# A change to a kernel

A Trainium2 kernel in raw Bass. Each change is traced through the code before it is run; then its result is given, and at the end why.

## The inputs

From the reference program:

~~~python
D_MODEL = 1024
BATCH = 1
SEQ = 256
DEPTH = 2
N_META = 16
DEEPNORM_ALPHA = (2 * DEPTH) ** 0.25
DEEPNORM_BETA = (8 * DEPTH) ** -0.25
LN_EPS = 1e-5
RG_WIDTH = 1344
RG_BLOCKS = 8
RG_BLOCK_W = RG_WIDTH // RG_BLOCKS
RG_CONV_W = 4
RG_C = 8.0
GLA_HEADS = 4
GLA_DK = D_MODEL // 2 // GLA_HEADS
GLA_DV = D_MODEL // GLA_HEADS
GLA_QK = GLA_HEADS * GLA_DK
GLA_VD = GLA_HEADS * GLA_DV
GLA_RANK = 16
GLA_TAU = 16.0
GLA_CHUNK = 64
GLA_PAD = (-N_META) % GLA_CHUNK
D_FF = 3584
N_EXPERTS = 8
TOP_K = 2
N_REC = (DEPTH + 1) // 2
N_GLA = DEPTH // 2
DEPTH_2 = 1
CHUNK = 64
Q_BLOCK = 128
EPS = 1e-6
MLA_HEADS = 8
MLA_NOPE = 64
MLA_ROPE = 32
MLA_QK = MLA_NOPE + MLA_ROPE
MLA_V = 64
MLA_Q_LORA = 384
MLA_KV_LORA = 256
ROPE_THETA = 10000.0
DIFF_HEADS = 4
DIFF_HEAD_DIM = 64
DIFF_V = 2 * DIFF_HEAD_DIM
REL_BUCKETS = 32
REL_MAX_DIST = 128
MIX_WIDTH = MLA_HEADS * MLA_V + DIFF_HEADS * DIFF_V
IN_WIDTH = sum(IN_WIDTHS)
IN_SPLITS = np.cumsum(IN_WIDTHS)[:-1].tolist()
N_GROUPS = 4
def setup_inputs(seed=0):
    out = dict(first_inputs(seed))
    for name, value in second_inputs(seed + 1).items():
        if name != "x":
            out[name + "_2"] = value
    return out
def setup_inputs(seed=0):
    import zlib
    import numpy as np
    out = dict(_drawn_inputs(seed))
    spreads = {}
    factors = {'rg_b_gates': 8.0,
     'gla_b_gate': 3.771,
     'gla_norm_g': 8.0,
     'b_ada_2': 2.726,
     'norm1_g_2': 6.603,
     'mla_cq_g_2': 8.0,
     'mla_ckv_g_2': 8.0,
     'mla_q_g_2': 8.0,
     'mla_k_g_2': 8.0,
     'diff_q_g_2': 8.0,
     'diff_k_g_2': 8.0,
     'lambda_q1_2': 8.0,
     'lambda_k1_2': 7.549,
     'lambda_q2_2': 8.0,
     'lambda_k2_2': 5.703,
     'diff_subln_g_2': 4.345,
     'norm2_g_2': 2.77,
     'b_rg_2': 7.099,
     'b_re_2': 8.0}
    for name, (base, spread) in spreads.items():
        noise = np.random.default_rng([zlib.crc32(name.encode()), seed]).standard_normal(out[name].shape)
        drawn = base * np.exp(spread * noise) if base else spread * noise
        out[name] = __import__('jax').numpy.asarray(drawn.astype(out[name].dtype))
    for name, factor in factors.items():
        out[name] = (out[name] * factor).astype(out[name].dtype)
    return out
~~~

## The kernel

This version passes the check below. Parts that the changes do not touch are left out, as marked.

~~~python
from contextlib import ExitStack
import math
import numpy as np
import concourse.bass as bass
from concourse import mybir
F32 = mybir.dt.float32
F32R = mybir.dt.float32r
I32 = mybir.dt.int32
U32 = mybir.dt.uint32
ALU = mybir.AluOpType
ACT = mybir.ActivationFunctionType
AX = mybir.AxisListType
# ... lines 13 to 15 left out
T = 272
CW = 2048
NRAW, NSPL = 4, 3
# ... lines 19 to 27 left out
TILES = [(2, 16, 0), (0, 128, 16), (1, 128, 144)]
XTILES = [(0, 128, 16), (1, 128, 144)]
QTILES = [(0, 128, 0), (1, 128, 128)]
C_ID, C_CM, C_SM, C_AM, C_IF, C_UP, C_IO, C_END = 0, 128, 256, 528, 912, 928, 1056, 1312
# ... lines 32 to 49 left out
    def up(self, *keys, by=1):
        self.n += by
        for key in keys:
            self.value[key] = self.n
        return by
    def label(self, key):
        self.value[key] = self.n
    def at(self, *key):
        return 1 if Sig.counting else self.value[key]
# ... lines 59 to 64 left out
    def take(self, e, *key):
        while self.back[self.turn] is None:
            self.turn = (self.turn + 1) % 8
        i = self.turn
        self.turn = (i + 1) % 8
        for sig, *mark in self.back[i]:
            e.wait_ge(sig.s, sig.at(*mark))
        self.back[i] = None
        assert not Sig.counting or key not in self.of, key
        self.of[key] = i
        return self.ps[i]
    def give(self, key, *backs):
        self.back[self.of[key]] = backs
# ... lines 78 to 89 left out
    def __init__(self, raw, hi, lo, pe, name=""):
        self.raw, self.hi, self.lo, self.pe, self.name = raw, hi, lo, pe, name
        self.chunks, self.split, self.index, self.stop, self.kept = [], [], {}, None, set()
    def add(self, key, rows, n, pieces, split=True, zero=False, keep=False):
        i = len(self.chunks)
        if keep:
            self.kept.add(i)
        if split:
            self.split.append(i)
        self.index[key] = i
        self.chunks.append((key, rows, n, pieces, len(self.split) - 1 if split else None, zero))
# ... lines 101 to 103 left out
def build(nc, d, out):
    ctx = ExitStack()
    sem = lambda name: ctx.enter_context(nc.semaphore(name))
    sb = lambda name, shape, dt=F32: ctx.enter_context(nc.sbuf_tensor(name, shape, dt))
    pe, act, dve, pool = (Sig(sem(f"s_{n}_done")) for n in ("pe", "act", "dve", "pool"))
    bank = Banks([ctx.enter_context(nc.psum_tensor(f"ps{i}", [128, 512], F32)) for i in range(8)])
# ... lines 110 to 112 left out
    M = Stream([Sig(sem(f"s_raw{i}_in")) for i in range(NRAW)], Sig(sem("s_hi")), Sig(sem("s_lo")), pe)
    cst = sb("cst", [128, C_END])
    with ExitStack() as own:
        right = lambda name, shape, dt=F32: own.enter_context(nc.sbuf_tensor(name, shape, dt, side="right"))
        xh = right("xh", [128, 8, T], F32R)
        xl = right("xl", [128, 8, T], F32R)
        raw = right("raw", [128, NRAW, CW])
# ... lines 120 to 123 left out
    right = lambda name, shape, dt=F32: ctx.enter_context(nc.sbuf_tensor(name, shape, dt, side="right"))
# ... lines 125 to 146 left out
    def by_rows(w, o, m, n):
        return lambda s: [(s.rearrange("p (k n) -> p k n", k=m), w[:, o:o + n].rearrange("(k p) n -> p k n", p=128))]
    def by_blocks(w, j, p):
        return lambda s: [(s.rearrange("p (i n) -> p i n", i=2), w[2 * p * j:2 * p * j + 2 * p, :].rearrange("(i p) n -> p i n", p=p))]
    w_rg, w_ro, w_gl, w_i2 = d["rg_w_in"][0], d["rg_w_out"][0], d["gla_w_in"][0], d["w_in_2"][0]
# ... lines 152 to 165 left out
    for j in range(6):
        M.add(("xr", j), 128, 8 * 224, by_rows(w_rg, 1344 + 224 * j, 8, 224))
    for j in range(4):
        M.add(("gt", j), 112, 2 * 3 * 336, gate_pieces(j), zero=True)
    for j in range(6):
        M.add(("gb", j), 128, 8 * 224, by_rows(w_rg, 224 * j, 8, 224))
    plan_ada(2)
    for j in range(6):
        M.add(("ro", j), 112, CW, by_blocks(w_ro, j, 112), keep=True)
    for j in range(14):
        M.add(("ffn", "g", j), 128, CW, by_rows(d["ffn_w_in"][0], 256 * j, 8, 256))
        M.add(("ffn", "u", j), 128, CW, by_rows(d["ffn_w_in"][0], 3584 + 256 * j, 8, 256))
        plan_ada(2 if j == 0 else 1 if j in FFN_ADA else 0)
# ... lines 179 to 194 stand in the diff
    def moe_order(ne, F):
        if F > 512:
            return [(x, e_) for e_ in range(ne) for x in "ud"]
        return [("u", 0)] + [y for e_ in range(ne) for y in [("u", e_ + 1)] * (e_ + 1 < ne) + [("d", e_)]]
    def plan_first(S, key):
        w_in, w_out = d["moe_w_in"][0], d["moe_w_out"][0]
        def chunk(x, u, nm, gi, j):
            if nm == "d":
                part = lambda v: w_out[bass.ds(v, 1), 256 * j:256 * j + 256, :].rearrange("e (p k) n -> p (e k) n", p=128)
                m = 2
            else:
                o, n = GROUPS[gi]
                o, m = o + (3584 if nm == "u" else 0), 1
                part = lambda v: w_in[bass.ds(v, 1), 128 * j:128 * j + 128, o:o + n].rearrange("e (k p) n -> p (e k) n", p=128)
            w = CW if nm == "d" else n
            pieces = lambda s, v: [(s[:, 0:w].rearrange("p (k n) -> p k n", k=m), part(v))]
            S.add((key, x, nm, gi, j, u), 128, w, pieces, split=False)
        for x in range(NP1):
            steps = [(nm, gi, j) for gi in range(len(GROUPS)) for nm in "gu" for j in range(8)]
# ... lines 214 to 255 left out
    main.pe, main.act, main.dve, main.S, main.bank = pe, act, dve, R1, bank
    second = Main()
    second.pe, second.act, second.dve, second.S, second.bank = pe, act, dve, R2, bank
    ROUNDS1, ROUNDS2 = ("m1b", "m1c", "m1d"), ("m2b", "m2c", "m2d")
    again1, again2 = Again("m1", NRING1, plan_first, ROUNDS1), Again("m2", NRING, plan_pairs, ROUNDS2)
    at = [0]
# ... lines 262 to 266 left out
    def ph(name, shape, dt=F32):
        return phase_ctx[0].enter_context(nc.sbuf_tensor(f"{name}_{at[0]}", shape, dt))
# ... lines 269 to 277 left out
    I = ph("I", [112, 12, T])
# ... lines 279 to 284 left out
    bgr = ph("bgr", [4, 128])
    ngb = ph("ngb", [128, 1024])
    bgT = ph("bgT", [128, 4])
    zT = ph("zT", [16, T])
# ... lines 289 to 294 left out
    kot = ph("kot", [128, 3, 512])
    vt = ph("vt", [128, 3, 1024])
    rt = ph("rt", [128, 2, 1024])
# ... lines 298 to 303 stand in the diff
    bias = sb("bias", [128, 4, 384])
    pf = sb("pf", [128, 2])
    w1 = dict(hh=ph("hh", [128, 2, 1024]), ahm=ph("ahm", [128, 28, 128]),
# ... lines 307 to 316 left out
    more1 = ph("more1", [128, NMORE1, CW])
# ... lines 318 to 362 left out
    def mm3(e, o, lh, ll, rh, rl, start, stop):
        e.matmul(o, lh, rh, start=start, stop=False)
        e.matmul(o, lh, rl, start=False, stop=False)
        return e.matmul(o, ll, rh, start=False, stop=stop)
    def weights(e, S, key):
        i = S.index[key]
        _, rows, n, _, s, _ = S.chunks[i]
        if s is None:
            e.wait_ge(S.raw[i % NRAW].s, S.raw[i % NRAW].at(i))
            return raw[0:rows, i % NRAW, 0:n]
        e.wait_ge(S.lo.s, S.lo.at(s))
        return whi[0:rows, s % NSPL, 0:n], wlo[0:rows, s % NSPL, 0:n]
    def used(S, key):
        return ("used", S.index[key])
    def split_hi(e, S, s):
        if s >= (len(S.split) if S.stop is None else S.stop):
            return
        i = S.split[s]
        _, rows, n, _, _, _ = S.chunks[i]
        e.wait_ge(S.raw[i % NRAW].s, S.raw[i % NRAW].at(i))
        if s >= NSPL:
            e.wait_ge(S.pe.s, S.pe.at("used", S.split[s - NSPL]))
        e.activation(whi[0:rows, s % NSPL, 0:n], raw[0:rows, i % NRAW, 0:n], ACT.Copy).then_inc(S.hi.s, S.hi.up((s,)))
    def split_half(e, S, s, half):
# ... lines 387 to 389 left out
        ins = e.tensor_tensor(wlo[:, s % NSPL, a], raw[:, i % NRAW, a], whi[:, s % NSPL, a].bitcast(F32), ALU.subtract)
        if half:
            ins.then_inc(S.lo.s, S.lo.up((s,)))
        else:
            ins.then_inc(dve.s, dve.up())
    def split_lo(e, S, s):
        if s >= (len(S.split) if S.stop is None else S.stop):
            return
        i = S.split[s]
        _, rows, n, _, _, _ = S.chunks[i]
        e.wait_ge(S.hi.s, S.hi.at(s))
        e.tensor_tensor(wlo[0:rows, s % NSPL, 0:n], raw[0:rows, i % NRAW, 0:n], whi[0:rows, s % NSPL, 0:n].bitcast(F32),
                        ALU.subtract).then_inc(S.lo.s, S.lo.up((s,)))
    def load_chunks(e, S, begin, end):
        for i in range(begin, end):
# ... lines 405 to 408 left out
            if i >= NRAW:
                p = S.chunks[i - NRAW][4]
                if p is None or i - NRAW in S.kept:
                    e.wait_ge(S.pe.s, S.pe.at("used", i - NRAW))
                else:
                    e.wait_ge(S.lo.s, S.lo.at(p))
# ... lines 415 to 417 left out
            for dst, src in pieces(slot):
                e.dma_start(dst, src).then_inc(S.raw[k].s, S.raw[k].up((i,), by=16))
# ... lines 420 to 426 left out
    def act_turn(e, key, tiles, nk, hi, gain=None, begin=0):
        c0, c1 = min(c for _, _, c in tiles), max(c + n for _, n, c in tiles)
        for k in range(begin, nk):
            p, o = bank(key, k)[:, c0:c1], hi[:, k, c0:c1]
            e.wait_ge(pe.s, pe.at(key, "T", k))
            if gain is not None and gain(k) is not None:
                e.activation(o, p, ACT.Copy, scale=gain(k)).then_inc(act.s, act.up((key, "hi", k)))
            else:
                e.activation(o, p, ACT.Copy).then_inc(act.s, act.up((key, "hi", k)))
    def dve_turn(e, key, tiles, nk, hi, lo, gain=None, begin=0):
        c0, c1 = min(c for _, _, c in tiles), max(c + n for _, n, c in tiles)
        for k in range(begin, nk):
            p, oh, ol = bank(key, k)[:, c0:c1], hi[:, k, c0:c1], lo[:, k, c0:c1]
            e.wait_ge(act.s, act.at(key, "hi", k))
            if gain is not None and gain(k) is not None:
                e.scalar_tensor_tensor(ol, p, gain(k), oh.bitcast(F32), ALU.mult, ALU.subtract).then_inc(dve.s, dve.up((key, "lo", k)))
            else:
                e.tensor_tensor(ol, p, oh.bitcast(F32), ALU.subtract).then_inc(dve.s, dve.up((key, "lo", k)))
    NTMP = 4
    def act_shift_turn(e, key, tiles, hi, gain, shift, tmp):
        c0, c1 = min(c for _, _, c in tiles), max(c + n for _, n, c in tiles)
        for k in (1, 3, 5, 7):
            x = tmp[:, k % NTMP, 0:c1 - c0]
            e.wait_ge(pe.s, pe.at(key, "T", k))
            if k >= NTMP:
                e.wait_ge(dve.s, dve.at(key, "lo", k - NTMP))
            e.activation(x, bank(key, k)[:, c0:c1], ACT.Identity, bias=shift(k), scale=gain(k)).then_inc(act.s, act.up((key, "x", k)))
            for j in (k - 1, k):
                sig = act if j % 2 else dve
                e.wait_ge(sig.s, sig.at(key, "x", j))
                e.activation(hi[:, j, c0:c1], tmp[:, j % NTMP, 0:c1 - c0], ACT.Copy).then_inc(act.s, act.up((key, "hi", j)))
    def dve_shift_turn(e, key, tiles, hi, lo, gain, shift, tmp):
        c0, c1 = min(c for _, _, c in tiles), max(c + n for _, n, c in tiles)
        def whole(k):
            e.wait_ge(pe.s, pe.at(key, "T", k))
            if k >= NTMP:
                e.wait_ge(dve.s, dve.at(key, "lo", k - NTMP))
            e.tensor_scalar(tmp[:, k % NTMP, 0:c1 - c0], bank(key, k)[:, c0:c1], gain(k), shift(k), ALU.mult, ALU.add).then_inc(
                dve.s, dve.up((key, "x", k)))
        def low(k):
            e.wait_ge(act.s, act.at(key, "hi", k))
            e.tensor_tensor(lo[:, k, c0:c1], tmp[:, k % NTMP, 0:c1 - c0], hi[:, k, c0:c1].bitcast(F32), ALU.subtract).then_inc(
# ... lines 469 to 489 left out
        for key in keys:
# ... lines 491 to 494 left out
    def pe_ada(e, j):
# ... lines 496 to 504 left out
        ins.then_inc(pe.s, pe.up(("ada", g), used(M, ("ada", j))))
        if r == 3:
            bank.give(("ada", g), (act, "ada_row", g))
    def act_ada(e, g):
# ... lines 509 to 511 left out
        e.activation(ada_row[g % 2], bank("ada", g)[:, 0:256], ACT.Copy).then_inc(act.s, act.up(("ada_row", g)))
# ... lines 513 to 533 left out
    def pe_last_two(e, key, acc, front, wkeys, x, meta, tiles=XTILES):
# ... lines 535 to 540 left out
        for t, n, cc in tiles:
            for m in range(4):
                wh, wl = w[m // 2]
# ... lines 544 to 546 left out
            ins.then_inc(pe.s, pe.up((key, "tile", t), *(used(M, k) for k in wkeys)))
# ... lines 548 to 554 left out
        for i, tiles in enumerate(groups):
# ... lines 556 to 602 left out
    def pe_turn_tiles(e, key, norm, tiles, nk, ahead, back=None):
# ... lines 604 to 644 left out
    def sp_setup(e):
        e.dma_start(cst[:, 0:C_CM], d["consts"][:, 0:C_CM]).then_inc(landed["ident"].s, landed["ident"].up(("all",), by=16))
# ... lines 647 to 649 left out
    def pool_setup(e):
# ... lines 651 to 665 left out
        e.dma_start(cst[:, C_CM:], d["consts"][:, C_CM:]).then_inc(landed["cst"].s, landed["cst"].up(("all",), by=16))
        for j in range(4):
            i = M.index["gt", j]
            p = M.chunks[i - NRAW][4]
            if p is None:
                e.wait_ge(pe.s, pe.at("used", i - NRAW))
            else:
                e.wait_ge(M.lo.s, M.lo.at(p))
# ... lines 674 to 678 left out
    def pe_spin_apart(e, key, n, width=512):
# ... lines 680 to 699 left out
    def act_setup(e):
        act_turn(e, "x0", TILES, 5, xh)
        e.wait_ge(M.raw[0].s, M.raw[0].at(0))
        for key, a in XR0:
# ... lines 704 to 712 left out
        e.activation(silp[:, :, 0:1], silc.unsqueeze(2), ACT.Silu).then_inc(act.s, act.up(("silc",)))
    def dve_setup(e):
# ... lines 715 to 717 left out
        for key, a in XR0:
            e.wait_ge(M.hi.s, M.hi.at(*key))
            e.tensor_tensor(wlo[:, 0, a], raw[:, 0, a], whi[:, 0, a].bitcast(F32), ALU.subtract).then_inc(M.lo.s, M.lo.up(key))
# ... lines 721 to 730 left out
    def pe_rg_in(e, key, back):
        for j in range(6):
            if (key, j) == ("xr", 0):
                e.wait_ge(M.lo.s, M.lo.at("first"))
                wh, wl = (a[:, 0, 0:1792].rearrange("p (k n) -> p k n", k=8) for a in (whi, wlo))
            else:
                wh, wl = (w.rearrange("p (k n) -> p k n", k=8) for w in weights(e, M, (key, j)))
            for i in range(2):
                m = 2 * j + i
                p = bank.take(e, key, m)[0:112, 0:T]
                for k in range(8):
                    if key == "xr" and m == 0:
                        if k == 4:
                            e.wait_ge(M.lo.s, M.lo.at(0))
                        e.wait_ge(dve.s, dve.at("x0", "lo", k))
                    ins = mm3(e, p, wh[:, k, 112 * i:112 * i + 112], wl[:, k, 112 * i:112 * i + 112], xh[:, k, :], xl[:, k, :],
                              k == 0, k == 7)
                ins.then_inc(pe.s, pe.up((key, m), used(M, (key, j))) if i else pe.up((key, m)))
# ... lines 749 to 751 left out
    def pe_rg(e):
        pe_rg_in(e, "xr", "conv")
        for j in range(4):
            wh, wl = (w.rearrange("p (g k n) -> p g k n", g=2, k=3) for w in weights(e, M, ("gt", j)))
            e.wait_ge(dve.s, dve.at("xc", 3 * j + 2))
            for mt in range(3):
                for g in range(2):
# ... lines 759 to 763 left out
                    ins.then_inc(pe.s, pe.up(("gt", 3 * j + mt, g), used(M, ("gt", j))))
# ... lines 765 to 770 left out
        for j in range(4):
            wh, wl = (w.rearrange("p (i n) -> p i n", i=2) for w in weights(e, M, ("ro", j)))
# ... lines 773 to 780 left out
            ins.then_inc(pe.s, pe.up(used(M, ("ro", j))))
# ... lines 782 to 787 left out
    def act_rg(e):
        s = NSPL
        def behind(m):
            e.wait_ge(dve.s, dve.at("conv", m))
            e.activation(xch[:, m, :], X2[:, m, :], ACT.Copy).then_inc(act.s, act.up(("xc", m)))
        for m in range(12):
# ... lines 794 to 800 left out
            e.activation(X1[:, m, 3:275], p, ACT.Copy).then_inc(act.s, act.up())
# ... lines 802 to 834 left out
        def high(j):
            for m in range(3 * j, 3 * j + 3):
                e.wait_ge(dve.s, dve.at("ym", m))
                e.activation(xch[:, m, :], I[:, m, :], ACT.Copy).then_inc(act.s, act.up(("yh", m)))
# ... lines 839 to 972 left out
    def pe_ffn(e):
        e.wait_ge(landed["cst"].s, landed["cst"].at("all"))
        for j in range(14):
            for nm in "gu":
                wh, wl = (w.rearrange("p (k n) -> p k n", k=8) for w in weights(e, M, ("ffn", nm, j)))
                for i in range(2):
                    p = bank.take(e, "f" + nm, 2 * j + i)[:, 0:T]
                    for k in range(8):
                        if j == 0 and nm == "g" and i == 0:
                            e.wait_ge(dve.s, dve.at("x1", "lo", k))
                        ins = mm3(e, p, wh[:, k, 128 * i:128 * i + 128], wl[:, k, 128 * i:128 * i + 128], xh[:, k, :], xl[:, k, :],
                                  k == 0, k == 7)
                    ins.then_inc(pe.s, pe.up(("f" + nm, 2 * j + i), used(M, ("ffn", nm, j))) if i else pe.up(("f" + nm, 2 * j)))
# ... lines 986 to 997 left out
        for j in range(12):
            wh, wl = (w.rearrange("p (i n) -> p i n", i=2) for w in weights(e, M, ("ffn", "d", j)))
# ... lines 1000 to 1007 left out
            ins.then_inc(pe.s, pe.up(used(M, ("ffn", "d", j))))
# ... lines 1009 to 1012 left out
        pe_turn_tiles(e, "x2", "ln1", TILES, 8, 6)
        pe.label(("end_ffn",))
    def act_ffn(e, s):
        e.wait_ge(pe.s, pe.at("end_rg"))
        e.wait_ge(dve.s, dve.at("end_rg"))
        for j in range(14):
# ... lines 1019 to 1021 left out
            for f in (2 * j, 2 * j + 1):
# ... lines 1023 to 1026 left out
                e.activation(g, bank("fg", f)[:, 0:T], ACT.Silu).then_inc(act.s, act.up(("fg", f)))
                e.wait_ge(dve.s, dve.at("fu", f))
                e.activation(fah[:, f, :], g, ACT.Copy).then_inc(act.s, act.up(("fa", f)))
# ... lines 1030 to 1039 left out
    def dve_ffn(e, s):
# ... lines 1041 to 1059 left out
        for j in range(13):
            split_lo(e, M, s)
            s += 1
        dve_ln_tiles(e, "ln1", (TILES[:2], TILES[2:]))
        split_lo(e, M, s)
        s += 1
        dve_shift_turn(e, "x2", TILES, xh, xl, ln_gain(8), ln_shift(8), ln_tmp)
# ... lines 1067 to 1070 left out
    on = vt
    def pool_gla(e):
        e.wait_ge(pe.s, pe.at("ln1", "tile", 1))
        e.dma_start(bgr[:, :], d["gla_b_gate"][0].rearrange("(a n) -> a n", a=4)).then_inc(landed["bgr"].s, landed["bgr"].up(("all",), by=16))
        e.dma_start(ngb[:, :], d["gla_norm_g"][0].rearrange("(a h) n -> a (h n)", a=1).partition_broadcast(128)).then_inc(
            landed["ngb"].s, landed["ngb"].up(("all",), by=16))
        e.wait_ge(pe.s, pe.at("end_ffn"))
        e.dma_start(wgu, d["gla_w_gate_up"][0]).then_inc(landed["wgu"].s, landed["wgu"].up(("all",), by=16))
# ... lines 1079 to 1084 stand in the diff
            m = 2 * j + i
            p = bank.take(e, key, m)[:, 0:T]
            for k in range(8):
                ins = mm3(e, p, wh[:, k, 128 * i:128 * i + 128], wl[:, k, 128 * i:128 * i + 128], xh[:, k, :], xl[:, k, :], k == 0, k == 7)
            ins.then_inc(pe.s, pe.up((key, m), used(M, (key, j))) if i else pe.up((key, m)))
            bank.give((key, m), (dve, key, m))
    def pe_tokm(e, key, j, tiles, n, tx=None):
        wh, wl = (w.rearrange("p (k n) -> p k n", k=8) for w in weights(e, M, (key, j)))
        for t, nt, cc in tiles:
            p = bank.take(e, key, j, t)[0:nt, 0:n]
            for k in range(8):
                if tx is not None and t == tiles[0][0]:
                    e.wait_ge(dve.s, dve.at(tx, "lo", k))
                ins = mm3(e, p, xh[:, k, cc:cc + nt], xl[:, k, cc:cc + nt], wh[:, k, :], wl[:, k, :], k == 0, k == 7)
            ins.then_inc(pe.s, pe.up((key, j, t), used(M, (key, j))))
            bank.give((key, j, t), (act, key, j, t))
    def pe_rows_out(e, key, acc, tiles, tx, chunks):
        for j in range(chunks):
            wh, wl = (w.rearrange("p (i n) -> p i n", i=2) for w in weights(e, M, (key, j)))
            for i in range(2):
                k = 2 * j + i
                e.wait_ge(dve.s, dve.at(tx, "lo", k))
                for t, n, cc in tiles:
                    for q in range(2):
# ... lines 1109 to 1135 stand in the diff
        pe_ada_columns(e, 2)
        pe_chan(e, "gq", 0)
        pe_chan(e, "gq", 1)
# ... lines 1139 to 1145 stand in the diff
            p = bank.take(e, "ko", t)
            for hh in range(4):
                ins = e.transpose(p[0:n, 128 * hh:128 * hh + 128], E4[:, hh, cc:cc + n], idn)
# ... lines 1149 to 1151 left out
        for t, n, cc in XTILES:
            p = bank.take(e, "sc", t)
            for hh in range(4):
                ins = e.matmul(p[:, 128 * hh:128 * hh + 128], E2[:, hh, cc:cc + 128], E1[:, hh, cc:cc + 128], start=True, stop=True)
# ... lines 1156 to 1166 stand in the diff
                p = bank.take(e, "kv", ch, pr)
                for hh in (2 * pr, 2 * pr + 1):
                    ins = e.matmul(p[:, 256 * (hh % 2):256 * (hh % 2) + 256], kot[p0:p0 + n, t, 128 * hh:128 * hh + 128],
                                   vt[p0:p0 + n, t, 256 * hh:256 * hh + 256], start=True, stop=True)
                ins.then_inc(pe.s, pe.up(("kv", ch, pr)))
                bank.give(("kv", ch, pr), (dve, "S", ch, pr))
        for t, n, cc in XTILES:
            e.wait_ge(dve.s, dve.at("S", 2 * t + 1, 1))
            for pr in range(2):
                p = bank.take(e, "o", t, pr)
                for hh in (2 * pr, 2 * pr + 1):
                    o = slice(256 * (hh % 2), 256 * (hh % 2) + 256)
                    e.matmul(p[:, o], sc[:, t, 128 * hh:128 * hh + 128], vt[:, t, 256 * hh:256 * hh + 256], start=True, stop=False)
# ... lines 1180 to 1184 left out
        pe_tokm(e, "gr", 3, XTILES, 256)
# ... lines 1186 to 1188 left out
        def turn(k, t):
            if t == 0:
                p[k] = bank.take(e, "x3", k)
            return e.transpose(p[k][:, XTILES[t][2]:XTILES[t][2] + 128], on[:, t, 128 * k:128 * k + 128], idn)
# ... lines 1193 to 1196 left out
        for k in range(8):
# ... lines 1198 to 1200 left out
            bank.give(("x3", k), (dve, "x3", "lo", k))
        acc = {(t, q): bank.take(e, "ln2", t, q) for t, _, _ in XTILES for q in range(2)}
        pe_rows_out(e, "go", acc, XTILES, "x3", 2)
        pe_ada(e, 18)
        pe_last_two(e, "ln2", acc, None, [("go", 2), ("go", 3)],
                    lambda m, cc, n: (xh[:, 4 + m, cc:cc + n], xl[:, 4 + m, cc:cc + n]), [])
        for j in range(19, 23):
            pe_ada(e, j)
        pe_ada_columns(e, 4)
# ... lines 1210 to 1220 stand in the diff
        e.activation(fl(E1), fl(E1), ACT.Ln, bias=1.0).then_inc(act.s, act.up(("ln1p",)))
        split_hi(e, M, s)
        s += 1
# ... lines 1224 to 1227 left out
        e.activation(fl(E1), fl(lg), ACT.Exp, scale=1.0 / 16).then_inc(act.s, act.up(("E1",)))
        e.activation(fl(E3), fl(bb), ACT.Exp, scale=1.0 / 16).then_inc(act.s, act.up(("E3",)))
        for j in range(4):
# ... lines 1231 to 1237 stand in the diff
                    e.activation(kot[0:n, t, :], bank("ko", t)[0:n, :], ACT.Copy).then_inc(act.s, act.up(("ko", t)))
                for t, n, _ in tiles:
                    if t == tiles[-1][0] and (key, j) != ("gr", 2):
                        split_hi(e, M, s)
                        s += 1
                    e.wait_ge(pe.s, pe.at(key, j, t))
                    e.activation(dst[0:n, t, 256 * j:256 * j + 256], bank(key, j, t)[0:n, 0:256], f).then_inc(act.s, act.up((key, j, t)))
        split_hi(e, M, s)
        s += 1
        for t, n, _ in XTILES:
            e.wait_ge(pe.s, pe.at("gr", 3, t))
            e.activation(rt[0:n, t, 768:1024], bank("gr", 3, t)[0:n, 0:256], ACT.Silu).then_inc(act.s, act.up(("gr", 3, t)))
        split_hi(e, M, s)
        s += 1
        act_turn(e, "x3", XTILES, 8, xh)
        split_hi(e, M, s)
        s += 1
        act_ln_tiles(e, "ln2", XTILES[:1], lambda: act_ada(e, 4))
        act_router_turn(e, "x4", ln_gain(16), ln_shift(16))
        act.label(("end_gla",))
        return s
# ... lines 1259 to 1275 stand in the diff
        for hh in range(4):
            e.tensor_tensor_scan(bb[:, hh, :], cst[:, C_SM:C_SM + T], lg[:, hh, :], 0.0, ALU.mult, ALU.add).then_inc(dve.s, dve.up())
        e.wait_ge(dve.s, dve.n)
# ... lines 1279 to 1289 left out
        split_lo(e, M, s)
        s += 1
        for j in range(2):
            for m in (2 * j, 2 * j + 1):
                p = bank("gk", m)[:, 0:T]
                e.wait_ge(pe.s, pe.at("gk", m))
# ... lines 1296 to 1298 left out
                e.tensor_tensor(E4[:, m, :], p, E4[:, m, :], ALU.mult).then_inc(dve.s, dve.up(("gk", m)))
        split_lo(e, M, s)
# ... lines 1301 to 1305 left out
        for j in range(2):
            for m in (2 * j, 2 * j + 1):
                p, f = bank("gq", m)[:, 0:T], 128.0 ** -0.5
                e.wait_ge(pe.s, pe.at("gq", m))
                e.scalar_tensor_tensor(E1[:, m, :], p, f, E1[:, m, :], ALU.mult, ALU.mult).then_inc(dve.s, dve.up())
                e.scalar_tensor_tensor(E3[:, m, :], p, f, E3[:, m, :], ALU.mult, ALU.mult).then_inc(dve.s, dve.up(("gq", m)))
            for _ in range(1 + j):
# ... lines 1313 to 1318 stand in the diff
            for hh in range(4):
                e.copy_predicated(sc[:, t, 128 * hh:128 * hh + 128], cst[:, C_CM:C_CM + 128].bitcast(U32),
                                  bank("sc", t)[:, 128 * hh:128 * hh + 128]).then_inc(dve.s, dve.up(("sc", t)))
        dve_ada(e, 3)
# ... lines 1323 to 1328 stand in the diff
                if ch and pr == 0:
                    e.wait_ge(dve.s, dve.n)
                for hh in (2 * pr, 2 * pr + 1):
                    o, a = Sst[:, ch, 256 * hh:256 * hh + 256], bank("kv", ch, pr)[:, 256 * (hh % 2):256 * (hh % 2) + 256]
                    if ch == 0:
                        e.tensor_copy(o, a).then_inc(dve.s, dve.up(("S", ch, pr)))
# ... lines 1335 to 1337 left out
        e.wait_ge(act.s, act.at("gr", 2, 1))
        e.wait_ge(landed["ngb"].s, landed["ngb"].at("all"))
        for t in range(2):
            e.tensor_tensor(rt[:, t, 0:768], rt[:, t, 0:768], ngb[:, 0:768], ALU.mult).then_inc(dve.s, dve.up())
        split_lo(e, M, s)
        s += 1
        for t in range(2):
            z = slice(4 * t, 4 * t + 4)
# ... lines 1346 to 1359 left out
            e.wait_ge(act.s, act.at("gr", 3, t))
            e.tensor_tensor(rt[:, t, 768:1024], rt[:, t, 768:1024], ngb[:, 768:1024], ALU.mult).then_inc(dve.s, dve.up())
            e.wait_ge(dve.s, dve.n)
            e.tensor_tensor(on[:, t, :], on[:, t, :], rt[:, t, :], ALU.mult).then_inc(dve.s, dve.up(("og", t)))
# ... lines 1364 to 1381 left out
        up = cst[:, C_UP:C_UP + 128]
        e.matmul(p[:, 0:ne], up, masks[:, 0, 0:ne], start=True, stop=True)
        e.matmul(p[:, 16:16 + ne], up, masks[:, 1, 0:ne], start=True, stop=False)
        ins = e.matmul(p[:, 16:16 + ne], one[:, :], masks[:, 0, 0:ne], start=False, stop=True)
# ... lines 1386 to 1412 left out
    def load_ring(e, C, slots, main):
        for i, (_, _, _, pieces, _, _) in enumerate(C.S.chunks):
# ... lines 1415 to 1420 left out
            for dst, src in pieces(slot):
                e.dma_start(dst, src).then_inc(C.S.raw[i % len(slots)].s, C.S.raw[i % len(slots)].up((i,), by=16))
    def load_first(e, C, main):
        place = {}
        for i, ((key, x, _, _, _, u), _, _, pieces, _, _) in enumerate(C.S.chunks):
# ... lines 1426 to 1436 left out
            for dst, src in pieces(slot, place[key, s]):
                e.dma_start(dst, src).then_inc(C.S.raw[i % NRING1].s, C.S.raw[i % NRING1].up((i,), by=16))
    def pair_weights(e, C, slots, key, m):
        both = []
        for u in range(2):
            i = C.S.index[(*key, u)]
            n = C.S.chunks[i][2]
            e.wait_ge(C.S.raw[i % len(slots)].s, C.S.raw[i % len(slots)].at(i))
# ... lines 1445 to 1450 left out
        key, rank, back, number, many = (srt[:, i, :] for i in range(5))
# ... lines 1452 to 1491 left out
    def pe_first(e, C, key, w, extra=None):
# ... lines 1493 to 1580 left out
        def up(x, before):
            for i in range(4):
                e.wait_ge(C.act.s, C.act.at(key, "part", x, i))
            a = xg1[:, x % 2]
            step = 0
            for gi, (o, n) in enumerate(GROUPS):
                for nm in "gu":
                    ps_, po = [], None
                    for j in range(8):
                        both = pair_weights(e, C, SLOTS1, (key, x, nm, gi, j), 1)
                        for what in ("mo", "om")[j % 2]:
                            if what == "o":
                                po = po or bk.take(e, key, nm + "o", x, gi)
                                for c in range(4):
                                    ins = e.matmul(po[32 * c:32 * c + 32, 0:n // 4], a[:, j, 128:160], quarter(both[0][:, 0, :], n, c),
                                                   start=j == 0, stop=j == 7)
                                continue
                            for b in range(n // 512):
                                if j == 0:
                                    ps_.append(bk.take(e, key, nm, x, gi, b))
                                for v in range(2):
                                    ins = e.matmul(ps_[b][64 * v:64 * v + 64, :], a[:, j, 64 * v:64 * v + 64],
                                                   both[v][:, 0, 512 * b:512 * b + 512], start=j == 0, stop=j == 7)
                        ins.then_inc(C.pe.s, C.pe.up(*pair_used(C, (key, x, nm, gi, j)), (key, nm, x, gi)))
                        step += 1
                        if step == 2 and before >= 0:
                            scatter(before)
                        if x + 1 < NP1 and step == 10:
                            choose_sel(x + 1)
                        if x + 1 < NP1 and 11 <= step < 15:
                            part(x + 1, step - 11)
                        if gi and nm == "g" and j == 0:
                            turn(x, gi - 1)
                        if extra is not None:
                            extra(e, x, step)
                    for b in range(n // 512):
                        bk.give((key, nm, x, gi, b), (C.act, key, "silu", x, gi, b) if nm == "g" else (C.dve, key, "mul", x, gi, b))
                    bk.give((key, nm + "o", x, gi), (C.act, key, "siluo", x, gi) if nm == "g" else (C.dve, key, "mulo", x, gi))
# ... lines 1619 to 1653 left out
    def act_first(e, C, key, w, extra=None):
        bk = C.bank
        def choose_sel(x):
# ... lines 1657 to 1660 left out
            e.activation(w["selT"][:, x % 2].rearrange("p t n -> p (t n)"), bk(key, "sel", x)[:, :], ACT.Copy).then_inc(
                C.act.s, C.act.up((key, "selT", x)))
            e.wait_ge(C.pe.s, C.pe.at(key, "sel", x))
            e.activation(w["gs"][:, x % 2, :], bk(key, "gs", x)[:, 0:2], ACT.Copy).then_inc(C.act.s, C.act.up((key, "gs", x)))
        def part(x, i):
            e.wait_ge(C.pe.s, C.pe.at(key, "part", x, i))
            e.activation(xg1[:, x % 2, 2 * i:2 * i + 2, :], bk(key, "part", x, i)[:, 0:320].rearrange("p (k n) -> p k n", k=2),
                         ACT.Copy).then_inc(C.act.s, C.act.up((key, "part", x, i)))
        def turn(x, gi):
# ... lines 1670 to 1673 left out
            for b in range(n // 512):
                e.wait_ge(C.pe.s, C.pe.at(key, "turn", x, gi, b))
                e.activation(w["ahm"][:, f + 4 * b:f + 4 * b + 4, :].rearrange("p k n -> p (k n)"), bk(key, "turn", x, gi, b)[:, :],
                             ACT.Copy).then_inc(C.act.s, C.act.up((key, "ah", x, gi, b)))
# ... lines 1678 to 1680 left out
            e.activation(v.rearrange("p (c i) n -> p i c n", i=4) if n == 2048 else v.rearrange("p (i c) n -> p i c n", c=4),
                         bk(key, "turno", x, gi)[:, 0:128 * m].rearrange("p (i c n) -> p i c n", i=m, c=4),
                         ACT.Copy).then_inc(C.act.s, C.act.up((key, "aho", x, gi)))
        def up(x):
            step = 0
            for gi, (o, n) in enumerate(GROUPS):
                for nm in "gu":
                    for j in range(8):
                        step += 1
                        if x + 1 < NP1 and step == 10:
                            choose_sel(x + 1)
                        if x + 1 < NP1 and 11 <= step < 15:
                            part(x + 1, step - 11)
                        if gi and nm == "g" and j == 0:
                            turn(x, gi - 1)
                        if extra is not None:
                            extra(e, x, step)
                    if nm == "g":
                        e.wait_ge(C.pe.s, C.pe.at(key, "g", x, gi))
                        for b in range(n // 512):
                            if gi or x:
                                y_, g_ = (x, gi - 1) if gi else (x - 1, 1)
                                e.wait_ge(C.pe.s, C.pe.at(key, "turno", y_, g_))
                            e.activation(w["sgm"][:, b, :], bk(key, "g", x, gi, b)[:, :], ACT.Silu).then_inc(
                                C.act.s, C.act.up((key, "silu", x, gi, b)))
                        e.activation(w["sgo"][:, 0:n // 4], bk(key, "go", x, gi)[:, 0:n // 4], ACT.Silu).then_inc(
                            C.act.s, C.act.up((key, "siluo", x, gi)))
# ... lines 1708 to 1724 left out
    def dve_first(e, C, key, w, r, extra=None, between=None):
# ... lines 1726 to 1747 left out
        def up(x):
            step = 0
            for gi, (o, n) in enumerate(GROUPS):
                for nm in "gu":
                    for j in range(8):
                        step += 1
                        if step == 2 and x:
                            gather_out(x - 1)
                        if extra is not None:
                            extra(e, x, step)
                e.wait_ge(C.pe.s, C.pe.at(key, "u", x, gi))
                for b in range(n // 512):
                    g = w["sgm"][:, b, :]
                    e.wait_ge(C.act.s, C.act.at(key, "silu", x, gi, b))
                    e.tensor_tensor(g, g, bk(key, "u", x, gi, b)[:, :], ALU.mult).then_inc(C.dve.s, C.dve.up((key, "mul", x, gi, b)))
                g = w["sgo"][:, 0:n // 4]
                e.wait_ge(C.act.s, C.act.at(key, "siluo", x, gi))
                e.tensor_tensor(g, g, bk(key, "uo", x, gi)[:, 0:n // 4], ALU.mult).then_inc(C.dve.s, C.dve.up((key, "mulo", x, gi)))
            choose(x + 2)
# ... lines 1767 to 1788 left out
        for r, key in enumerate(ROUNDS1):
# ... lines 1790 to 1809 left out
    def load_flag(engine, n, key, when=None):
# ... lines 1811 to 1832 left out
    def act_moe_copy(e, key, hh, src, ts=(0, 1)):
# ... lines 1834 to 1943 left out
        for nm in ("pos0", "pos1", "posr", "relb"):
            e.wait_ge(landed[nm].s, landed[nm].at("all"))
        e.tensor_copy(pf[:, :], pi[:, :]).then_inc(dve.s, dve.up(("pf",)))
        for dst, src in ((i2, pkb), (j2, pi)):
# ... lines 1948 to 1984 left out
    def pe_pairs(e, C, key, w, extra=None):
# ... lines 1986 to 2027 left out
        def up(x, before):
            e.wait_ge(C.act.s, C.act.at(key, "part", x, 1))
            u = 128 * (x % 2)
            step = 0
            for nm in "gu":
                p = bk.take(e, key, nm, x)
                for kh in range(2):
                    both = pair_weights(e, C, SLOTS, (key, x, nm, kh), 4)
                    for k in range(4):
                        kk_ = 4 * kh + k
                        for v in range(2):
                            ins = e.matmul(p[64 * v:64 * v + 64, :], xg[:, kk_, u + 64 * v:u + 64 * v + 64], both[v][:, k, :],
                                           start=kk_ == 0, stop=kk_ == 7)
                    ins.then_inc(C.pe.s, C.pe.up(*pair_used(C, (key, x, nm, kh)), (key, nm, x)))
                    step += 1
                    if step == 1 and x + 1 < NP:
                        choose_sel(x + 1)
                    if step == 2 and before >= 0:
                        scatter(before)
                    if step in (2, 3) and x + 1 < NP:
                        part(x + 1, step - 2)
                    if extra is not None:
                        extra(e, x, step)
                bk.give((key, nm, x), (C.act, key, "silu", x) if nm == "g" else (C.dve, key, "mul", x))
# ... lines 2052 to 2081 left out
    def act_pairs(e, C, key, w, extra=None):
# ... lines 2083 to 2105 left out
        def up(x):
            for step in range(1, 5):
                if step == 1 and x + 1 < NP:
                    choose_sel(x + 1)
                if step == 2:
                    e.wait_ge(C.pe.s, C.pe.at(key, "g", x))
                    if x >= 2:
                        e.wait_ge(C.pe.s, C.pe.at(key, "turn", x - 2))
                    e.activation(w["sg"][:, x % 2, :], bk(key, "g", x)[:, :], ACT.Silu).then_inc(C.act.s, C.act.up((key, "silu", x)))
                if step in (2, 3) and x + 1 < NP:
                    part(x + 1, step - 2)
                if extra is not None:
                    extra(e, x, step)
# ... lines 2119 to 2139 left out
    def dve_pairs(e, C, key, w, r, extra=None):
# ... lines 2141 to 2151 left out
        def up(x):
            for step in range(1, 5):
                if step == 4:
                    g = w["sg"][:, x % 2, :]
                    e.wait_ge(C.act.s, C.act.at(key, "silu", x))
                    e.wait_ge(C.pe.s, C.pe.at(key, "u", x))
                    e.tensor_tensor(g, g, bk(key, "u", x)[:, :], ALU.mult).then_inc(C.dve.s, C.dve.up((key, "mul", x)))
                if extra is not None:
                    extra(e, x, step)
            choose(x + 2)
# ... lines 2162 to 2191 left out
        for r, key in enumerate(ROUNDS2):
# ... lines 2193 to 2282 left out
    def act_tokm(e, key, j, tiles, s, dst, f=ACT.Copy):
# ... lines 2284 to 2459 left out
    def pe_mid(e):
# ... lines 2461 to 2473 left out
        for j in range(2):
            wh, wl = (w.rearrange("p (k n) -> p k n", k=3) for w in weights(e, M, ("uq", j)))
# ... lines 2476 to 2481 left out
        wh, wl = (w.rearrange("p (k n) -> p k n", k=2) for w in weights(e, M, ("ukv", 0)))
# ... lines 2483 to 2513 left out
        for j in range(2):
            wh, wl = (w.rearrange("p (i n) -> p i n", i=2) for w in weights(e, M, ("wo", j)))
# ... lines 2516 to 2908 left out
        M.stop = first_split
# ... lines 2910 to 2920 left out
        M.stop = len(M.split)
# ... lines 2922 to 2927 left out
        M.stop = first_split
# ... lines 2929 to 2939 left out
        M.stop = len(M.split)
# ... lines 2941 to 3010 left out
~~~

## The check

Each version is built for the chip and then run in the instruction-level simulator with its race detector on. The run must end, and the outputs must be finite and agree with the reference within bounds. A version can fail by a data race, a semaphore race, a deadlock, NaN or inf, wrong values, a read of memory that it has not written, or a refusal by the build. The simulator fills memory that was never written with NaN and refuses most reads of bytes that still belong to an earlier tile. The race detector takes semaphore waits and drains, with what follows from them, as order. Queue order serves between TensorE's matmuls and transposes, except in the row-tile case below; on another engine it does not order a compute instruction's write after an earlier compute instruction's read, whatever the distance. It also counts as data races, when nothing orders them, two engines on one PSUM bank and 32-partition quadrant, reads included; two matmuls from different row tiles of one tiling mode into one bank and quadrant; and two Pool instructions in which different Q7 cores both read or both write the same 16 partitions, the cores being counted from each operand's start partition. A wait on an engine's compute instruction covers its earlier compute instructions. Most reads of SBUF or PSUM bytes last written under another tensor's name are refused, padding included.

## Change 1, to the kernel above

~~~diff
--- before.py
+++ after.py
@@ -179,16 +179,17 @@
     plan_ada(2)
     for j in range(14):
         M.add(("ffn", "d", j), 128, CW, by_blocks(d["ffn_w_out"][0], j, 128), keep=True)
-    M.add(("gz", 0), 128, 128, by_rows(w_gl, 3072, 8, 16))
     for j in range(2):
         M.add(("gk", j), 128, CW, by_rows(w_gl, 512 + 256 * j, 8, 256))
+        if j == 0:
+            M.add(("gz", 0), 128, 128, by_rows(w_gl, 3072, 8, 16))
         plan_ada(2)
     for j in range(2):
         M.add(("gq", j), 128, CW, by_rows(w_gl, 256 * j, 8, 256))
     plan_ada(2)
     for nm, o in (("gv", 1024), ("gr", 2048)):
         for j in range(4):
-            M.add((nm, j), 128, CW, by_rows(w_gl, o + 256 * j, 8, 256))
+            M.add((nm, j), 128, CW, by_rows(w_gl, o + 256 * j, 8, 256), keep=nm == "gv")
     for j in range(4):
         M.add(("go", j), 128, CW, by_blocks(d["gla_w_out"][0], j, 128))
     plan_ada(8)
@@ -298,6 +299,7 @@
     Sst = ph("Sst", [128, 4, 1024])
     sc = ph("sc", [128, 2, 512])
     mv8 = ph("mv8", [128, 8, 2])
+    xm = ph("xm", [128, 8, 32])
     wgu = h[0:16, 2, 0:512]
     phase()
     early.close()
@@ -1079,6 +1081,17 @@
         for s in (act, dve):
             e.wait_ge(s.s, s.at("end_ffn"))
         pool_ln(e, 1)
+    def pe_first_blocks(e, key, chunk, tx, backs):
+        wh, wl = (w.rearrange("p (k n) -> p k n", k=8) for w in weights(e, M, chunk))
+        p = [bank.take(e, key, i)[:, 0:T] for i in range(2)]
+        for k in range(8):
+            e.wait_ge(dve.s, dve.at(tx, "lo", k))
+            for i in range(2):
+                ins = mm3(e, p[i], wh[:, k, 128 * i:128 * i + 128], wl[:, k, 128 * i:128 * i + 128], xh[:, k, :], xl[:, k, :],
+                          k == 0, k == 7)
+        ins.then_inc(pe.s, pe.up((key, 0), (key, 1), used(M, chunk)))
+        for i in range(2):
+            bank.give((key, i), backs[i])
     def pe_chan(e, key, j, first=None):
         wh, wl = (w.rearrange("p (k n) -> p k n", k=8) for w in weights(e, M, (key, j)))
         for i in range(2):
@@ -1109,27 +1122,44 @@
                         ins = mm3(e, acc[t, q][:, :], xh[:, k, cc:cc + n], xl[:, k, cc:cc + n],
                                   wh[:, i, 512 * q:512 * q + 512], wl[:, i, 512 * q:512 * q + 512], k == 0, k == 7)
             ins.then_inc(pe.s, pe.up((key,), used(M, (key, j))))
+    def pe_meta_values(e, j):
+        i = M.index["gv", j]
+        w = raw[:, i % NRAW, 0:CW].rearrange("p (k n) -> p k n", k=8)
+        o = slice(256 * (j % 2), 256 * (j % 2) + 256)
+        p = bank("gvm", j // 2) if j % 2 else bank.take(e, "gvm", j // 2)
+        if j == 0:
+            e.wait_ge(dve.s, dve.at("xm"))
+        for r in range(2):
+            for c in range(4):
+                ins = e.matmul(p[32 * c:32 * c + 32, o], xm[:, 4 * r + c, :], w[:, 4 * r + c, :], start=r == 0, stop=r == 1)
+        ins.then_inc(pe.s, pe.up(("gvm", j // 2), used(M, ("gv", j))))
+        if j % 2:
+            bank.give(("gvm", j // 2), (dve, "gvm", j // 2))
+    def dve_meta_values(e, b):
+        o = vt[0:16, 2, 512 * b:512 * b + 512]
+        e.wait_ge(pe.s, pe.at("gvm", b))
+        e.tensor_copy(o, bank("gvm", b)[0:16, :]).then_inc(dve.s, dve.up())
+        for c in range(1, 4):
+            e.wait_ge(dve.s, dve.n)
+            e.tensor_tensor(o, o, bank("gvm", b)[32 * c:32 * c + 16, :], ALU.add).then_inc(dve.s, dve.up(("gvm", b)))
     def pe_gla(e):
+        pe_first_blocks(e, "gk", ("gk", 0), "x2", [(dve, "gk", i) for i in range(2)])
         wh, wl = (w.rearrange("p (k n) -> p k n", k=8) for w in weights(e, M, ("gz", 0)))
         p = bank.take(e, "gz")[0:16, 0:T]
         for k in range(8):
-            e.wait_ge(dve.s, dve.at("x2", "lo", k))
             ins = mm3(e, p, wh[:, k, :], wl[:, k, :], xh[:, k, :], xl[:, k, :], k == 0, k == 7)
         ins.then_inc(pe.s, pe.up(("gz",), used(M, ("gz", 0))))
-        bank.give(("gz",), (act, "zT"))
         for j in (10, 11):
             pe_ada(e, j)
-        p = bank.take(e, "bg")
         e.wait_ge(landed["bgr"].s, landed["bgr"].at("all"))
-        e.transpose(p[:, 0:4], bgr[:, :], cst[0:4, C_ID:C_ID + 4]).then_inc(pe.s, pe.up(("bg",)))
-        bank.give(("bg",), (dve, "bgT"))
+        e.transpose(bank("gz")[:, 288:292], bgr[:, :], cst[0:4, C_ID:C_ID + 4]).then_inc(pe.s, pe.up(("bg",)))
+        bank.give(("gz",), (act, "zT"), (dve, "bgT"))
         e.wait_ge(act.s, act.at("zT"))
         e.wait_ge(landed["wgu"].s, landed["wgu"].at("all"))
         for hh in range(4):
             p = bank.take(e, "lg", hh)
             e.matmul(p[:, 0:T], wgu[:, 128 * hh:128 * hh + 128], zT[:, :], start=True, stop=True).then_inc(pe.s, pe.up(("lg", hh)))
             bank.give(("lg", hh), (dve, "lg", hh))
-        pe_chan(e, "gk", 0)
         pe_chan(e, "gk", 1)
         for j in (12, 13):
             pe_ada(e, j)
@@ -1139,7 +1169,8 @@
         for j in (14, 15):
             pe_ada(e, j)
         for j in range(2):
-            pe_tokm(e, "gv", j, TILES, 256)
+            pe_tokm(e, "gv", j, XTILES, 256)
+            pe_meta_values(e, j)
         pe_ada_columns(e, 3)
         e.wait_ge(dve.s, dve.at("gk", 3))
         for t, n, cc in TILES:
@@ -1156,11 +1187,13 @@
             ins.then_inc(pe.s, pe.up(("sc", t)))
             bank.give(("sc", t), (dve, "sc", t))
         for j in range(2, 4):
-            pe_tokm(e, "gv", j, TILES, 256)
+            pe_tokm(e, "gv", j, XTILES, 256)
+            pe_meta_values(e, j)
         for j in range(3):
             pe_tokm(e, "gr", j, XTILES, 256)
         e.wait_ge(act.s, act.at("gv", 3, 1))
         e.wait_ge(act.s, act.at("ko", 1))
+        e.wait_ge(dve.s, dve.at("gvm", 1))
         for ch in range(4):
             t, p0, n = ((2, 0, 16), (0, 0, 64), (0, 64, 64), (1, 0, 64))[ch]
             for pr in range(2):
@@ -1210,11 +1243,11 @@
         pe_turn_tiles(e, "x4", "ln2", QTILES, 8, 6, by_turns)
         pe.label(("end_gla",))
     def act_gla(e, s):
+        split_hi(e, M, s)
+        s += 1
         e.wait_ge(pe.s, pe.at("gz"))
         e.activation(zT[:, :], bank("gz")[0:16, 0:T], ACT.Copy).then_inc(act.s, act.up(("zT",)))
         act_ada(e, 2)
-        split_hi(e, M, s)
-        s += 1
         e.wait_ge(dve.s, dve.at("E1"))
         e.activation(fl(E1), fl(E1), ACT.Exp).then_inc(act.s, act.up())
         e.wait_ge(act.s, act.n)
@@ -1231,7 +1264,7 @@
             split_hi(e, M, s)
             s += 1
         act_ada(e, 3)
-        for key, tiles, dst, f in (("gv", TILES, vt, ACT.Copy), ("gr", XTILES, rt, ACT.Silu)):
+        for key, tiles, dst, f in (("gv", XTILES, vt, ACT.Copy), ("gr", XTILES, rt, ACT.Silu)):
             for j in range(4 if key == "gv" else 3):
                 for t, n, cc in TILES if (key, j) == ("gv", 2) else ():
                     e.wait_ge(pe.s, pe.at("ko", t))
@@ -1259,17 +1292,19 @@
     def dve_gla(e, s):
         e.wait_ge(pe.s, pe.at("end_ffn"))
         e.wait_ge(act.s, act.at("end_ffn"))
+        split_lo(e, M, s)
+        s += 1
         e.memset(sc[:, :, :], 0.0).then_inc(dve.s, dve.up(("zero",)))
+        e.wait_ge(dve.s, dve.at("x2", "lo", 7))
+        e.tensor_tensor(xm[:, :, :], xh[:, :, 0:32].bitcast(F32), xl[:, :, 0:32].bitcast(F32), ALU.add).then_inc(dve.s, dve.up(("xm",)))
         e.wait_ge(pe.s, pe.at("bg"))
-        e.tensor_copy(bgT[:, :], bank("bg")[:, 0:4]).then_inc(dve.s, dve.up(("bgT",)))
+        e.tensor_copy(bgT[:, :], bank("gz")[:, 288:292]).then_inc(dve.s, dve.up(("bgT",)))
         e.wait_ge(dve.s, dve.n)
         for hh in range(4):
             e.wait_ge(pe.s, pe.at("lg", hh))
             e.tensor_scalar(lg[:, hh, :], bank("lg", hh)[:, 0:T], bgT[:, hh:hh + 1], None, ALU.add).then_inc(dve.s, dve.up(("lg", hh)))
         e.wait_ge(dve.s, dve.n)
         e.scalar_tensor_tensor(fl(E1), fl(lg), -1.0, fl(lg), ALU.mult, ALU.min).then_inc(dve.s, dve.up(("E1",)))
-        split_lo(e, M, s)
-        s += 1
         e.wait_ge(act.s, act.at("ln1p"))
         e.scalar_tensor_tensor(fl(lg), fl(lg), 0.0, fl(E1), ALU.min, ALU.subtract).then_inc(dve.s, dve.up())
         e.wait_ge(dve.s, dve.n)
@@ -1313,6 +1348,7 @@
                 split_lo(e, M, s)
                 s += 1
         dve_ln_finish(e, "ln1", 1, XTILES)
+        dve_meta_values(e, 0)
         e.wait_ge(dve.s, dve.at("zero"))
         for t, n, cc in XTILES:
             e.wait_ge(pe.s, pe.at("sc", t))
@@ -1323,6 +1359,8 @@
         for j in range(6):
             split_lo(e, M, s)
             s += 1
+            if j == 3:
+                dve_meta_values(e, 1)
         for ch in range(4):
             for pr in range(2):
                 e.wait_ge(pe.s, pe.at("kv", ch, pr))
~~~

### Trace

1. Hunks in order.
- Stream plan: `("gz",0)` moves behind `("gk",0)`; the `gv` chunks get `keep=True`.
- New SBUF tensor `xm` [128,8,32].
- New `pe_first_blocks`: two banks, `gk` 0 and 1.
- New `pe_meta_values` and `dve_meta_values`: banks `gvm` 0 and 1, read `raw` and `xm`, write `vt[0:16,2]`.
- `pe_gla`: `gk0` first; the `bg` transpose now writes `bank("gz")[:, 288:292]`; `give(("gz",))` has two backs; `pe_chan(e,"gk",0)` removed.
- `gv` runs on XTILES plus the meta values; a new wait on `dve "gvm",1`.
- `act_gla`: one `split_hi` moves to the top; `gv` uses XTILES.
- `dve_gla`: one `split_lo` moves to the top; `xm` is written; `bgT` is read from the `gz` bank; `dve_meta_values` 0 and 1 are called.

2. The `gz` bank now has three users. TensorE program:
- `gz` matmuls into `[0:16, 0:272]`, then `pe.up(("gz",))`; call that value n.
- `pe_ada` 10 and 11.
- `e.wait_ge(landed["bgr"]...)`.
- `e.transpose(bank("gz")[:, 288:292], ...)`, which raises `"bg"`.
- `bank.give(...)`, which only records backs and emits nothing.
- `e.wait_ge(act.s, act.at("zT"))`.

ScalarE: `e.wait_ge(pe.s, pe.at("gz"))`, then `e.activation(zT, bank("gz")[0:16, 0:T], Copy)`. The read covers quadrant 0. The transpose of `bgr` [4,128] writes all 128 partitions, quadrants 0 to 3, columns 288 to 291 of the same 512-column bank.

3. Is the transpose ordered against the `zT` read? The read waits for `pe >= n`, which is reached before the transpose issues, so the read does not follow the transpose. In the other direction TensorE would need a wait implying `act "zT"` before the transpose. The explicit wait stands after it. Before the change the transpose had its own `bank.take(e,"bg")` and the pair never met. The Trainium skill, "PSUM — Partial Sum Buffer", states that two engines on one bank and quadrant collide even at disjoint columns, so columns 0:272 against 288:292 give no protection.

4. Can an intervening wait give that order indirectly? The candidates are `landed["bgr"]` and the waits in `pe_ada` 10 and 11.
- `bgr` is loaded after `pe "ln1","tile",1`, earlier than `zT`; it carries nothing about it.
- The weight waits: stream order is gk0, gz, ada, ada, gk1. A split chunk is waited through `S.lo`, which follows `S.hi`, a ScalarE instruction. `dve_ffn` ends with one `split_lo` after its thirteen; call its index a. `act_gla` now opens with `split_hi` of a+1 and `dve_gla` with `split_lo` of a+1. With gz as a, gk0 is a−1, both before `zT`. The next `split_hi` stands after `ln1p`.
- `ln1p` follows `dve "E1"`, which follows `pe "lg"`, which follows the transpose. If `pe_ada` 10 or 11 waited on that split, the program would deadlock, and the same position after `ln1p` held before the change. So those waits cannot reach past `ln1p`.
- The only ScalarE instructions between the `gz` wait and `E1` are `zT` and `act_ada(e,2)`, raising `("ada_row",2)`. `pe_ada` gives bank `("ada",g)` back on `ada_row g` at `r == 3`; with j = 4g+r, j=11 is g=2, r=3. `act_ada` 2 copies that bank, so it follows `pe_ada` 11, and TensorE meets `ada_row 2` when it retakes that bank or in `pe_ada_columns(e, 2)`, which stands after the transpose. No take stands between `pe_ada` 11 and the transpose.
- A take inside `pe_ada` at j=10 or 11 could wait only on marks given earlier; the `zT` back is recorded after the transpose.

The body of `pe_ada` is left out, but no printed line orders the transpose with the `zT` read. The pair is unordered on bank `gz`, quadrant 0.

5. VectorE on the same bank. `e.wait_ge(pe.s, pe.at("bg"))` then `tensor_copy(bgT, bank("gz")[:, 288:292])` reads all quadrants. Does it follow `zT`? Its earlier waits are `pe`/`act "end_ffn"`, `M.hi` of a+1, `dve "x2","lo",7` and `pe "bg"`. `M.hi` a+1 is the ScalarE instruction before `zT`, and `bg` does not imply `zT` by step 4. ScalarE does not wait on `bgT` either. A ScalarE read and a VectorE read meet in quadrant 0 with no order, and the check counts reads. This is a second conflict.

6. Earlier instructions. `pe_first_blocks` waits `dve "x2","lo",k` for each k before reading `xh`/`xl`; the removed wait in the `gz` loop is covered because TensorE has already passed k=7. The moved `split_hi` waits for the raw landing and for `used` of split a+1−3, an ffn `d` chunk finished before `end_ffn`. `split_lo` waits `M.hi`. The `xm` add waits `dve "x2","lo",7`, whose predecessors waited `act "hi"` for each k, so `xh` and `xl` are complete. Columns 0:32 lie inside the 272 columns that TILES writes. Both inputs start at partition 0. `xm` costs 8×32×4 = 1024 bytes per partition; the total cannot be formed from the printed lines. `xm` is a `ph` tensor of the same phase as `sc`, written after the `end_ffn` waits.

7. Bank rotation. Before the `lg` takes, gk0, gk1 and gz are held, and ada 2. gk0 and gk1 come back on `dve "gk"`, late in `dve_gla`. The four `lg` takes could land on a bank whose back is `gk`, which would wait on a mark that needs `lg`. Counting from gk0 = i: gk1 = i+1, gz = i+2, and `lg` takes the next four non-held banks among i+3 to i+7. Ada 2 is at most one of them; if taken, its `ada_row 2` follows `zT`, already passed. The takes reach at most i+7, so they do not wrap onto gk0. `pe_chan("gk",1)` then takes i+7 and possibly i, whose back `dve "gk",0` would need only E4 and `pe "gk",0`; whether E4's path needs later TensorE work lies in omitted lines. No cycle is shown, and any would come after step 4.

8. Meta values. For j=0: bank `gvm` 0, columns 0:256, r=0 starts quadrants 0..3, r=1 accumulates. j=1 uses columns 256:512 with `start` again, clearing bits but not data after group 0 ended. All eight matmuls have K=128, one row tile. `raw` is read after `weights` waited `S.lo`, and `keep` makes the reload wait for `used`, whose label is overwritten by the later increment. `dve_meta_values` waits `pe "gvm"` and itself between adds; each add has one PSUM input, starting at partition 32c, and one SBUF input. `kv` waits `dve "gvm",1`, the last add. These close.

9. Ranking. The conflicts in steps 4 and 5 follow from missing order in the printed waits, hold on every schedule for a detector that goes by semaphores, and occur at the start of `pe_gla`, ahead of the bank rotation of step 7 and the meta values. A build refusal over space or the new operands would come earlier but nothing printed shows one. The forecast is a data race on the `gz` bank: the `zT` read against the `bg` transpose or the `bgT` read.

Verdict before the run: it fails with a data race (chance of passing: 7 in 100).

### Result

The version failed with a data race.

~~~text
PsumBankConflict: PSUM bank conflict (core 0): PE WRITE(ps3) and the earlier Activation READ(ps3) both use PSUM bank 3, partitions 0-31, and nothing orders them: the earlier instruction is Activation instruction #280 and engine PE is only synchronized with Activation instructions through #278.
Prior Instruction I-36612 : ACT Activation wait:S[s_pe_done]>=167 out=[dt.float32@zT_2_set:[[272, 16], [1, 272]]] in=[dt.float32@ps3_set:[[512, 16], [1, 272]], 0, 1, 0] func=ActivationFunctionType.Copy  update:S[s_act_done]++1
Current Instruction I-25307 :  PE Matmult wait:S[s_bgr_in]>=16 out=[dt.float32@ps3_set+288:[[512, 128], [1, 4]]] in=[dt.float32@cst_set:[[1312, 4], [1, 4]], dt.float32@bgr_2_set:[[128, 4], [1, 128]]] start_tensor_calc=True stop_tensor_calc=True is_transpose=True tile_size=(32, 128) tile_position=(0, 0)  update:S[s_pe_done]++1
~~~

## Trying a fix

Steps 4 and 5 hold. PE's write to ps3+288 is the bg transpose; Activation #280 is the zT copy from that bank, and PE is synchronized only through #278. Waiting for zT before the transpose orders both; VectorE's bgT read then follows through "bg".

~~~diff
--- before.py
+++ after.py
@@ -1153,7 +1153,7 @@
             pe_ada(e, j)
         e.wait_ge(landed["bgr"].s, landed["bgr"].at("all"))
+        e.wait_ge(act.s, act.at("zT"))
         e.transpose(bank("gz")[:, 288:292], bgr[:, :], cst[0:4, C_ID:C_ID + 4]).then_inc(pe.s, pe.up(("bg",)))
         bank.give(("gz",), (act, "zT"), (dve, "bgT"))
-        e.wait_ge(act.s, act.at("zT"))
         e.wait_ge(landed["wgu"].s, landed["wgu"].at("all"))
         for hh in range(4):
~~~

The transpose now follows the zT read, and the bgT copy follows the transpose, so all three uses of the bank are ordered. The zT copy needs "gz", raised earlier, and a split_hi with older dependencies, so the moved wait closes no cycle. No count or space changes. What remains is a fault hidden behind this one, in the bank rotation, the kept raw slots or the meta values; printed lines show none, but several bodies are left out. Chance of passing: 82 in 100.

The patched version passed the check.

The run confirms that the moved wait cures the race and that no other fault shows in the simulator; the patched version was not run on a chip. The order added is the one the shared bank needs, and what it gives up is any overlap of the `bg` transpose with the `zT` copy. Another place, which was not run, would be the transpose ahead of the `gz` matmuls, with a VectorE wait on `zT` before the `bgT` copy.

## Why change 1 failed

The rule is in the Trainium skill, "PSUM — Partial Sum Buffer": two engines on one bank and quadrant collide even at disjoint columns. Before the change the `zT` wait also stood after the transpose, and `bank.take(e, "bg")` protected the pair by giving the transpose its own bank.

By that page a chip is harmed when the two accesses overlap in time: a collision error and wrong data for the reader. How often they overlap is not run.

The trace in hindsight. Step 3 decided it. One label in step 4, "with j = 4g+r, j=11 is g=2, r=3", is an inference, since the lines that map `pe_ada`'s j to g and r are left out; the printed calls agree with it, as `pe_ada` 10 and 11 go with `act_ada(e, 2)` and 12 to 15 with `act_ada(e, 3)`. Step 4 also rested on the left-out `pe_ada` body; the message confirms that no indirect order reaches the read. Step 7 calls gk0, gk1, gz and ada 2 held before the `lg` takes, yet `give` has already run for gk0, gk1 and gz, and by the inferred label for ada 2 as well, so `take` would wait on their backs and not skip them; its consecutive numbering also assumes that no bank held from earlier lies between them. The patched version keeps that rotation and `xm`, and its pass settles the deadlock doubt in the simulator and the space doubt in the build.

To carry over. When a TensorE output is moved into spare columns of a PSUM bank already in use, list every engine that touches that bank and quadrant, and check that waits, direct or through other instructions, order every two accesses by different engines, two reads included. A wait on a reader that stands after the new write does not order that write behind the read.
